# A change to a kernel

A Trainium2 kernel in raw Bass. Each change is traced through the code before it is run; then its result is given, and at the end why.

## The inputs

From the reference program:

~~~python
D_MODEL = 2048
BATCH = 1
SEQ = 256
DEPTH = 2
CHUNK = 64
NORM_EPS = 1e-6
NEG_INF = -1e30
A_HEADS = 16
A_KV_HEADS = 4
A_GROUP = A_HEADS // A_KV_HEADS
A_HEAD_DIM = 64
A_WINDOW = 128
A_WIN_CHUNKS = A_WINDOW // CHUNK
A_BAND = A_WIN_CHUNKS * CHUNK
REL_BUCKETS = 32
REL_MAX_DIST = 128
B_HEADS = 8
B_KEY_DIM = 128
B_VAL_DIM = 128
B_CONV = 4
LRU_WIDTH = D_MODEL
LRU_BLOCKS = 8
LRU_BLOCK_W = LRU_WIDTH // LRU_BLOCKS
LRU_C = 8.0
LRU_CONV = 4
D_FF = 4 * D_MODEL
N_EVEN = (DEPTH + 1) // 2
N_ODD = DEPTH // 2
A_Q = A_HEADS * A_HEAD_DIM
A_KV = A_KV_HEADS * A_HEAD_DIM
B_QK = B_HEADS * B_KEY_DIM
B_V = B_HEADS * B_VAL_DIM
B_CONV_CH = 2 * B_QK + B_V
EVEN_SPLITS = (A_Q, A_KV, A_KV, B_CONV_CH, B_V, B_HEADS, B_HEADS)
EVEN_IN = sum(EVEN_SPLITS)
EVEN_MIX = A_Q + B_V
kernel_name = 'hybrid_swa_gdn_rglru_block'
~~~

The reference program's inputs, by name, type and shape:

~~~text
x: float32 [1, 256, 2048]
norm_g: float32 [2, 4, 2048]
w_in_even: float32 [1, 2048, 5648]
w_out_even: float32 [1, 2048, 2048]
attn_sinks: float32 [1, 16]
rel_bias: float32 [32, 16]
gdn_conv_w: float32 [1, 4, 3072]
gdn_a_log: float32 [1, 8]
gdn_dt_bias: float32 [1, 8]
gdn_norm_g: float32 [1, 128]
w_in_odd: float32 [1, 2048, 4096]
w_out_odd: float32 [1, 2048, 2048]
rec_conv_w: float32 [1, 4, 2048]
rec_conv_b: float32 [1, 2048]
lru_gate_w: float32 [1, 2, 8, 256, 256]
lru_gate_b: float32 [1, 2, 2048]
lru_lambda: float32 [1, 2048]
w_up: float32 [2, 2048, 8192]
w_down: float32 [2, 8192, 2048]
~~~

## The kernel

This version passes the check below. Parts that the changes do not touch are left out, as marked.

~~~python
from contextlib import ExitStack
import concourse.bass as bass
from concourse import mybir
import numpy as np
ALU = mybir.AluOpType
ACT = mybir.ActivationFunctionType
AXX = mybir.AxisListType.X
F32 = mybir.dt.float32
F32R = mybir.dt.float32r
P = 128
T = 256
D = 2048
KT = D // P
EPS = 1e-6
NEG = -1e30
HEADS_A, KV_HEADS, DH = 16, 4, 64
HEADS_B = 8
C = 128
NCH = T // C
HG = 4
FF = 4 * D
LRU_C = 8.0
PAIR = 2
BW = 512
SLOTS = 4
BT = BW // P
EVEN_QKV, EVEN_GATE, EVEN_ATT = 6, 2, 3
PP_IN = D // (P * PAIR)
MLP_PARTS = 2
HT = FF // P // MLP_PARTS
UP_BLOCKS = HT // BT
PP_DOWN = HT // PAIR
MLP_PAIRS = MLP_PARTS * (UP_BLOCKS * PP_IN + (D // BW) * PP_DOWN)
PAIRS_EVEN_IN = (EVEN_QKV + EVEN_GATE + EVEN_ATT) * PP_IN
PAIRS_OUT = (D // BW) * PP_IN
PAIRS_ODD = 4 * PP_IN + 4 * (2 + PP_IN)
TOTAL_PAIRS = PAIRS_EVEN_IN + PAIRS_OUT + MLP_PAIRS + PAIRS_ODD + PAIRS_OUT + MLP_PAIRS
COL_G = 0
COL_CONVB = COL_G + 8 * KT
COL_GN = COL_CONVB + 4 * 24
COL_RCW = COL_GN + 1
COL_RCB = COL_RCW + 4 * KT
COL_GB = COL_RCB + KT
COL_LAM = COL_GB + 2 * KT
NCOLS = COL_LAM + KT
REL = 384
LEVELS = 7
K_ID, K_ONES, K_TRI = 0, P, 2 * P
K_LEV = 3 * P
NCONST = K_LEV + LEVELS * P
def t5_onehot():
    rel = np.arange(REL) - (T - 1)
    n = np.abs(rel)
    large = 8 + (np.log(np.maximum(n, 1).astype(np.float32) / np.float32(8)) / np.float32(np.log(16.0))
                 * np.float32(8)).astype(np.int32)
    b = np.where(rel > 0, 16, 0) + np.where(n < 8, n, np.minimum(large, 15))
    return (np.arange(32)[:, None] == b[None, :]).astype(np.float32)
def shape_constants():
    i = np.arange(P)
    c = np.zeros((P, NCONST), np.float32)
    c[:, K_ID:K_ID + P] = np.eye(P)
    c[:, K_ONES:K_ONES + P] = 1.0
    c[:, K_TRI:K_TRI + P] = i[:, None] <= i[None, :]
    for l in range(LEVELS):
        s = 1 << l
        j, q = i[:, None], i[None, :]
        c[:, K_LEV + l * P:K_LEV + (l + 1) * P] = (q // s == j // s + 1) & (q // (2 * s) == j // (2 * s))
    return c
def trunk(nc, x_d, stream_d, ba_d, cols_d, rows_d, rel_bias_d, const_d, onehot_d, out_d):
    bias_rows_d = nc.dram_tensor("bias_rows", (P, HEADS_A, REL), F32).ap()
    with ExitStack() as ctx:
        def sb(name, shape, dt=F32, where=ctx):
            return where.enter_context(nc.sbuf_tensor(name, shape, dt))
        sems = {}
        def S(name):
            if name not in sems:
                sems[name] = ctx.enter_context(nc.semaphore(name))
            return sems[name]
        ps = ctx.enter_context(nc.psum_tensor("ps", [P, 8, 512], F32))
        raw = sb("raw", [P, SLOTS, PAIR * BW])
# ... lines 81 to 88 left out
        r_post = sb("r_post", [P, T])
        ssq = sb("ssq", [P, BT, T])
        sq = sb("sq", [P, BT, T])
        ident, ones, tri = (con[:, k:k + P] for k in (K_ID, K_ONES, K_TRI))
        def g_col(layer, which, k):
            c0 = COL_G + (layer * 4 + which) * KT
            return cols[:, c0 + k:c0 + k + 1]
        eps_col = sb("eps_col", [P, 1])[:, 0:1]
        even = ExitStack()
# ... lines 98 to 105 left out
        with ExitStack() as tmp:
# ... lines 107 to 114 left out
            X = sb("X", [P, NCH, HG, C], where=tmp)
            XT = sb("XT", [P, NCH, HG, C], where=tmp)
# ... lines 117 to 120 left out
        MT = kb[:, :, :].rearrange("p h (c t) -> p c h t", c=NCH)
# ... lines 122 to 143 left out
            lc = sb("lc", [P, 8, KT], where=tmp)
# ... lines 145 to 147 left out
            ev = sb("ev", [P, BT, T], where=tmp)
        def MT4(c, h):
            return kb[:, :, :].rearrange("p h (c t) -> p (h c) t", c=NCH)[:, HG * c + h]
        UPS = {"up00": 0, "up01": 1, "up10": 2, "up11": 3}
        SECOND = {"down01": 0, "down11": 1}
        block = ctx.enter_context(nc.Block())
        starts, pair0, block0 = {}, 0, 0
        for name, blocks, pairs in (("even_in", 11, PAIRS_EVEN_IN), ("even_out", 4, PAIRS_OUT),
                                    ("up00", UP_BLOCKS, UP_BLOCKS * PP_IN), ("down00", 4, 4 * PP_DOWN),
                                    ("up01", UP_BLOCKS, UP_BLOCKS * PP_IN), ("down01", 4, 4 * PP_DOWN),
                                    ("odd_x", 4, 4 * PP_IN), ("odd_g", 4, 4 * (2 + PP_IN)),
                                    ("odd_out", 4, PAIRS_OUT),
                                    ("up10", UP_BLOCKS, UP_BLOCKS * PP_IN), ("down10", 4, 4 * PP_DOWN),
# ... lines 161 to 166 left out
            def __init__(self, eng, sem):
                self.eng, self.sem, self.n = eng, sem, 0
            def link(self, ins):
                ins.then_inc(self.sem, 1)
                self.n = self.n + 1
                self.eng.wait_ge(self.sem, self.n)
        def fori(eng, chain, count, per, body):
            n0 = chain.n
            with eng.Fori(0, count) as i:
                chain.n = n0 + i * per
                body(i)
            made = chain.n - (n0 + i * per) if False else per
            chain.n = n0 + count * made
        def rep(ap, n):
            return ap.unsqueeze(len(ap.shape)).to_broadcast(list(ap.shape) + [n])
        def tokens(ap):
            return ap.unsqueeze(1).to_broadcast([P, BT, T])
        def tiles(buf, i, n=BT):
            return buf[:, n * i:n * i + n] if isinstance(i, int) else buf[:, bass.ds(n * i, n)]
        def one(buf, i):
            return buf[:, i] if isinstance(i, int) else buf[:, bass.ds(i, 1)].rearrange("p o t -> p (o t)")
        def col(i):
            return cols[:, i:i + 1] if isinstance(i, int) else cols[:, bass.ds(i, 1)]
        def chunked(ap):
            return ap.rearrange("p h (c t) -> p c h t", c=NCH)
        STATS = {"even_pre": 0, "even_post": 1, "mlp0_pre": 2, "mlp0_post": 3,
                 "odd_pre": 4, "odd_post": 5, "mlp1_pre": 6, "mlp1_post": 7}
        PRES = {"even": 0, "mlp0": 1, "odd": 2, "mlp1": 3}
        LAYER = {"even": 0, "mlp0": 0, "odd": 1, "mlp1": 1}
        WHICH = {"even": 0, "mlp0": 2, "odd": 0, "mlp1": 2}
        lam = cols[:, COL_LAM:COL_LAM + KT]
        @block.sync
        def _(sp):
            sp.dma_start(cols[:, :], cols_d).then_inc(S("cols_in"), 16)
            for i in range(SLOTS):
                sp.dma_start(x[:, 4 * i:4 * i + 4], x_d[:, 4 * i:4 * i + 4]).then_inc(S(f"x_in{i}"), 16)
                sp.dma_start(raw[:, i], stream_d[i]).then_inc(S(f"raw_in{i}"), 16)
            with sp.Fori(1, TOTAL_PAIRS // SLOTS) as q:
                for i in range(SLOTS):
                    sp.wait_ge(S("lo_ready"), SLOTS * (q - 1) + i + 1)
                    sp.dma_start(raw[:, i], stream_d[bass.ds(SLOTS * q + i, 1)].rearrange("o p n -> (o p) n")
                                 ).then_inc(S(f"raw_in{i}"), 16)
            for i in range(4):
                sp.wait_ge(S("x_ready"), 3 * KT + 4 * i + 4)
                sp.dma_start(out_d[:, 4 * i:4 * i + 4], x[:, 4 * i:4 * i + 4]).then_inc(S("out_stored"), 16)
            sp.wait_ge(S("out_stored"), 64)
        @block.gpsimd
        def _(pool):
            pool.dma_start(con[:, :], const_d).then_inc(S("con_in"), 16)
            pool.dma_start(ba_w[:, :, :], ba_d).then_inc(S("ba_in"), 16)
            def add_squares(name):
                m = STATS[name]
                for i in range(1, 4):
                    pool.wait_ge(S("squared"), 4 * m + i + 1)
                    if i > 1:
                        pool.wait_ge(S("squares_added"), 3 * m + i - 1)
                    nc.gpsimd.tensor_tensor(ssq[:, :, :], ssq[:, :, :], sq[:, :, :], ALU.add
                                            ).then_inc(S("squares_added"), 1)
            add_squares("even_pre")
            pool.wait_ge(S("even_in_done"), 1)
            pool.dma_start(rows[:, :], rows_d).then_inc(S("rows_in"), 16)
            for g in range(2):
                for l in range(LEVELS):
                    if l == 0:
                        pool.wait_ge(S("at_ready"), g + 1)
                    else:
                        pool.wait_ge(S("p_ready"), 2 * (LEVELS * g + l))
                    if l == 1:
                        pool.wait_ge(S("xt0_ready"), g + 1)
                    mask = con[:, K_LEV + l * P:K_LEV + (l + 1) * P].unsqueeze(1).to_broadcast([P, 2 * HG, C])
                    nc.gpsimd.tensor_tensor(kb[:, :, :].rearrange("p h (c t) -> p (h c) t", c=NCH),
                                            At[:, :, :, :].rearrange("p c h t -> p (c h) t"), mask, ALU.mult
                                            ).then_inc(S("mt_ready"), 1)
            pool.wait_ge(S("gdn_done"), 1)
            pool.dma_start(rows_a[:, :], rows_d).then_inc(S("rows_a_in"), 16)
            pool.dma_start(rel_sb[:, :], rel_bias_d).then_inc(S("rel_in"), 16)
            pool.dma_start(oh_sb[:, :], onehot_d).then_inc(S("rel_in"), 16)
            for j in range(2):
                pool.dma_start(ksw[DH * j:DH * j + DH, :, :], att[DH * (1 - j):DH * (1 - j) + DH, 8:10, :]
                               ).then_inc(S("ksw_in"), 16)
            pool.wait_ge(S("brow_ready"), 1)
            pool.dma_start(bias_rows_d.rearrange("p h m -> h p m"),
                           brow[:, :].unsqueeze(1).to_broadcast([HEADS_A, P, REL])).then_inc(S("bias_stored"), 16)
            pool.wait_ge(S("bias_stored"), 16)
            skew = bass.AP(bias_rows_d.tensor, T - 1 - C, [[HEADS_A * REL - 1, P], [REL, HEADS_A], [1, T]])
            pool.dma_start(bias[:, :, :], skew).then_inc(S("bias_in"), 16)
            for name in list(STATS)[1:]:
                add_squares(name)
        @block.scalar
        def _(act):
            chain = Chain(act, S("act_chain"))
            ACTIVATE = nc.scalar.activation
            def split(q, i):
                s = i % SLOTS
                act.wait_ge(S(f"raw_in{s}"), 16 * (q + i // SLOTS) + 16)
                act.wait_ge(S("slots_free"), SLOTS * q + i + 1)
                ACTIVATE(wH[:, s], raw[:, s].rearrange("p (k n) -> p k n", k=PAIR), ACT.Copy
                         ).then_inc(S("hi_ready"), 1)
            def splits(q, i, a, b):
                for k in range(a, b):
                    split(q, i + SLOTS + k)
            def copy_low(q, done, B, s):
                act.wait_ge(S("slots_free"), SLOTS * q + done + SLOTS)
                ACTIVATE(lowp[:, s], ps[:, 4 * s:4 * s + 4, T:2 * T], ACT.Copy).then_inc(S("low_copied"), 1)
            def square(name, i, src):
                m = STATS[name]
                if i == 0 and m > 0:
                    act.wait_ge(S("sum_ready"), m)
                if i > 1:
                    act.wait_ge(S("squares_added"), 3 * m + i - 1)
                elif i == 1 and m > 0:
                    act.wait_ge(S("squares_added"), 3 * m)
                ACTIVATE(ssq[:, :, :] if i == 0 else sq[:, :, :], src, ACT.Square).then_inc(S("squared"), 1)
            def std(name, out, s):
                m = STATS[name]
                act.wait_ge(S("sum_ready"), m + 1)
                if name.endswith("_post") is False and m > 0:
                    pass
                ACTIVATE(out[:, :], ps[:, 4 * s + 3, 0:T], ACT.Sqrt, scale=1.0 / D, bias=eps_col
                         ).then_inc(S("std_ready"), 1)
            def operand(name):
                n = PRES[name]
                for k in range(KT):
                    if name == "even":
                        act.wait_ge(S(f"x_in{k // 4}"), 16)
                        act.wait_ge(S("cols_in"), 16)
                    else:
                        act.wait_ge(S("x_ready"), KT * (n - 1) + k + 1)
                    ACTIVATE(xs[:, k, 0, :], x[:, k, :], ACT.Copy, scale=g_col(LAYER[name], WHICH[name], k)
                             ).then_inc(S("xH_ready"), 1)
                    if name == "even" and k % 4 == 3:
                        split(0, k // 4)
                for i in range(4):
                    square(name + "_pre", i, x[:, 4 * i:4 * i + 4, :])
            act.wait_ge(S("eps_ready"), 1)
            operand("even")
            def even_block(b, q, s, func_out_of_previous):
                splits(q, 0, 0, 3)
                func_out_of_previous()
                splits(q, 0, 3, PP_IN)
                copy_low(q, PP_IN, b, s)
            def silu(b, out):
                act.wait_ge(S("preact_ready"), b + 1)
                ACTIVATE(out, cv[:, :, :], ACT.Silu).then_inc(S("silu_done"), 1)
            splits(0, 0, 0, PP_IN)
            copy_low(0, PP_IN, 0, 0)
            std("even_pre", r_pre, 1)
            even_block(1, 2, 1, lambda: silu(0, qkv[:, 0:4]))
            def two(i):
                for u in range(2):
                    b = 2 * i + 2 + u
                    even_block(b, 2 * b, u, lambda: silu(b - 1, qkv[:, bass.ds(4 * b - 4, 4)]))
# ... lines 319 to 381 left out
            for kv in range(KV_HEADS):
                act.wait_ge(S("max_ready"), kv + 1)
                for hh in range(4):
                    for c in range(NCH):
                        a, n = (0, C) if c == 0 else (C, 2 * C)
                        u = 4 * c + hh
                        ACTIVATE(sc[:, hh, a:a + n], sc[:, hh, a:a + n], ACT.Exp, bias=sm[:, 1, u:u + 1],
                                 accum_out=sm[:, 2, u:u + 1]).then_inc(S("exp_done"), 1)
                ACTIVATE(sm[:, 3, :], sm[:, 4, :], ACT.Exp).then_inc(S("exp_done"), 1)
                act.wait_ge(S("pt_mm"), 4 * kv + 4)
                ACTIVATE(pT[:, :, :], ps[:, 0:4, 0:3 * C], ACT.Copy).then_inc(S("pt_ready"), 1)
                for i in range(2):
                    act.wait_ge(S("att_o"), 2 * kv + i + 1)
                    ACTIVATE(xs[:, 2 * kv + i, 0, :], ps[:, 4 + i, 0:T], ACT.Copy).then_inc(S("aH_ready"), 1)
            def to_y(name, b, q, pairs, s, last):
                splits(q, 0, 0, pairs if not last else pairs - SLOTS)
                copy_low(q, pairs, 0, s)
            def out_phase(phase, name, pairs, q0, s0, squares=True, ends=False, extra={}):
                for b in range(4):
                    q = q0 + b * pairs // SLOTS
                    for p in range(pairs - SLOTS if ends and b == 3 else pairs):
                        splits(q, 0, p, p + 1)
                        if b == 0 and p in extra:
                            extra[p]()
                    copy_low(q, pairs, 0, (s0 + b) % 2)
                    if squares:
                        if phase in SECOND:
                            act.wait_ge(S("y_ready"), 4 * SECOND[phase] + b + 1)
                        else:
                            act.wait_ge(S("sets_free"), starts[phase][1] + b + 3)
                        square(name + "_post", b, y[:, 4 * b:4 * b + 4])
                if squares:
                    std(name + "_post", r_post, 0)
            def up_phase(phase, name):
                q0, B0 = starts[phase][0] // SLOTS, starts[phase][1]
                n0 = UPS[phase] * UP_BLOCKS
                def block_(b, s):
                    splits(q0 + 2 * b, 0, 0, PP_IN)
                    copy_low(q0 + 2 * b, PP_IN, 0, s)
                    if isinstance(b, int) and b == 0 and UPS[phase] % 2 == 0:
                        std(name + "_pre", r_pre, 1 - s)
                    act.wait_ge(S("relu_done"), n0 + b + 1)
                    ACTIVATE(tiles(hid, b)[:, :, 0, :], ev[:, :, :], ACT.Copy).then_inc(S("hidH"), 1)
                s0 = B0 % 2
                block_(0, s0)
                block_(1, 1 - s0)
                def two_(i):
                    for u in range(2):
                        block_(2 * i + 2 + u, (s0 + u) % 2)
                fori(act, chain, UP_BLOCKS // 2 - 1, 0, two_)
            def phase_args(phase):
                return starts[phase][0] // SLOTS, starts[phase][1] % 2
            out_phase("even_out", "even", PP_IN, *phase_args("even_out"))
            def mlp(l, name, ends):
                operand(name)
                up_phase(f"up{l}0", name)
                out_phase(f"down{l}0", name, PP_DOWN, *phase_args(f"down{l}0"), squares=False)
                up_phase(f"up{l}1", name)
                out_phase(f"down{l}1", name, PP_DOWN, *phase_args(f"down{l}1"), ends=ends)
            mlp(0, "mlp0", False)
            operand("odd")
            act.wait_ge(S("lam_abs"), 1)
            ACTIVATE(lc[:, 5, :], lc[:, 4, :], ACT.Exp, scale=-1.0).then_inc(S("lam_exp"), 1)
            p0, B0 = starts["odd_x"]
            def xb_high(b):
                act.wait_ge(S("xb_ready"), b + 1)
                ACTIVATE(xbs[:, 4 * b:4 * b + 4, 0, :], xb[:, 4 * b:4 * b + 4], ACT.Copy).then_inc(S("xbH"), 1)
            for b in range(4):
                s = (B0 + b) % 2
                for p in range(PP_IN):
                    splits(0, p0 + PP_IN * b + p, 0, 1)
                    if b > 0 and p == 5:
                        xb_high(b - 1)
                copy_low(0, p0 + PP_IN * (b + 1), 0, s)
                if b == 0:
                    std("odd_pre", r_pre, 1 - s)
            p0, B0 = starts["odd_g"]
            def sigmoids(it, u):
                s = (B0 + 3 * it + u) % 2
                act.wait_ge(S("slots_free"), p0 + 10 * it + u + 1 + SLOTS)
                for j in range(4):
                    sig = ACTIVATE(gt[:, u, j], ps[:, 4 * s + j, 0:T], ACT.Sigmoid,
                                   bias=col(COL_GB + KT * (j // 2) + 4 * it + 2 * u + j % 2))
                sig.then_inc(S("gates_out"), 1)
            def decays(it):
                act.wait_ge(S("gates_out"), 2 * it + 3)
                for u in range(2):
                    for j in range(2):
                        c_ = lc[:, 2, 4 * it + 2 * u + j:4 * it + 2 * u + j + 1]
                        ACTIVATE(th[:, u, j], gt[:, u, j], ACT.Tanh, scale=c_)
                        ACTIVATE(av[:, u, j], gt[:, u, j], ACT.Exp, scale=c_).then_inc(S("a_ready"), 1)
                act.wait_ge(S("a_ready"), 4 * it + 4)
                ACTIVATE(qv[:, :, :, :], av[:, :, :, :], ACT.Square).then_inc(S("a_squared"), 1)
            def root(it):
                act.wait_ge(S("q_ready"), it + 1)
                ACTIVATE(qv[:, :, :, :], qv[:, :, :, :], ACT.Sqrt, scale=-1.0).then_inc(S("q_sqrt"), 1)
            def gelu(it):
                act.wait_ge(S("ge_ready"), it + 1)
                ACTIVATE(ge[:, :, :], ge[:, :, :], ACT.Gelu_apprx_tanh).then_inc(S("gelu_done"), 1)
            def hg_high(it):
                act.wait_ge(S("hg_ready"), it + 1)
                ACTIVATE(xbs[:, 4 * it:4 * it + 4, 0, :], hv[:, :, :], ACT.Copy).then_inc(S("hgH"), 1)
# ... lines 484 to 503 left out
        def _(dve):
            chain = Chain(dve, S("dve_chain"))
            link = chain.link
            V = nc.vector
            nc.vector.memset(eps_col, EPS).then_inc(S("eps_ready"), 1)
            dve.sem_inc(S("slots_free"), SLOTS)
            dve.sem_inc(S("sets_free"), 2)
            dve.sem_inc(S("gates_out"), 1)
            nc.vector.memset(zp[:, :, 0:3], 0.0)
            def split(q, i):
                s = i % SLOTS
                dve.wait_ge(S("hi_ready"), SLOTS * q + i + 1)
                V.tensor_tensor(wL[:, s], raw[:, s].rearrange("p (k n) -> p k n", k=PAIR), wH[:, s].bitcast(F32),
                                ALU.subtract).then_inc(S("lo_ready"), 1)
            def splits(q, i, a, b):
                for k in range(a, b):
                    split(q, i + SLOTS + k)
            def add_parts(out, B, s):
                dve.wait_ge(S("low_copied"), B + 1)
                V.tensor_tensor(out, ps[:, 4 * s:4 * s + 4, 0:T], lowp[:, s], ALU.add).then_inc(S("sets_free"), 1)
                dve.wait_ge(S("sets_free"), B + 3)
            def rstd(name, buf):
                dve.wait_ge(S("std_ready"), STATS[name] + 1)
                link(V.reciprocal(buf[:, :], buf[:, :]))
            def operand(name, k):
                dve.wait_ge(S("xH_ready"), KT * PRES[name] + k + 1)
                V.scalar_tensor_tensor(out=xs[:, k, 1, :], in0=x[:, k, :], scalar=g_col(LAYER[name], WHICH[name], k),
                                       in1=xs[:, k, 0, :].bitcast(F32), op0=ALU.mult, op1=ALU.subtract
                                       ).then_inc(S("xL_ready"), 1)
            def post(name, following):
                rstd(name + "_post", r_post)
                for k in range(0, KT + 2, 2):
                    if k < KT:
                        link(V.tensor_tensor(y[:, k:k + 2], y[:, k:k + 2],
                                             r_post[:, :].unsqueeze(1).to_broadcast([P, 2, T]), ALU.mult))
                        for j in range(k, k + 2):
                            V.scalar_tensor_tensor(out=x[:, j, :], in0=y[:, j, :],
                                                   scalar=g_col(LAYER[name], WHICH[name] + 1, j),
                                                   in1=x[:, j, :], op0=ALU.mult, op1=ALU.add
                                                   ).then_inc(S("x_ready"), 1)
                    if k > 0 and following is not None:
                        operand(following, k - 2)
                        operand(following, k - 1)
            def convolve(buf, out, tap_col, k0, bias_col=None, taps=range(4)):
                for tap in taps:
                    for j in range(BT):
                        w = col(tap_col(tap) + k0 + j)
                        src = buf[:, j, tap:tap + T]
                        if tap == 0 and bias_col is None:
                            last = V.tensor_scalar(out[:, j], src, w, None, ALU.mult)
                        elif tap == 0:
                            last = V.tensor_scalar(out[:, j], src, w, col(bias_col + k0 + j), ALU.mult, ALU.add)
                        else:
                            last = V.scalar_tensor_tensor(out=out[:, j], in0=src, scalar=w, in1=out[:, j],
                                                          op0=ALU.mult, op1=ALU.add)
                    if tap < 3:
                        link(last)
                return last
            def log1p(w_, z, p, e, out):
                link(V.tensor_scalar_add(w_, e, 2.0))
                link(V.reciprocal(w_, w_))
                link(V.tensor_tensor(w_, w_, e, ALU.mult))
                link(V.tensor_tensor(z, w_, w_, ALU.mult))
                link(V.tensor_scalar(p, z, 1.0 / 15, None, ALU.mult))
                for k in (13, 11, 9, 7, 5, 3):
                    link(V.scalar_tensor_tensor(out=p, in0=p, scalar=1.0 / k, in1=z, op0=ALU.add, op1=ALU.mult))
                link(V.scalar_tensor_tensor(out=p, in0=p, scalar=1.0, in1=w_, op0=ALU.add, op1=ALU.mult))
                link(V.tensor_scalar(out, p, 2.0, None, ALU.mult))
            for k in range(KT):
                operand("even", k)
                if k % 4 == 3:
                    split(0, k // 4)
            def even_block(b, q, s):
                splits(q, 0, 0, PP_IN)
                if not isinstance(b, int) or b < EVEN_QKV:
                    add_parts(zp[:, :, 3:3 + T], b, s)
                    if isinstance(b, int) and b == 0:
                        rstd("even_pre", r_pre)
                    link(V.tensor_tensor(zp[:, :, 3:3 + T], zp[:, :, 3:3 + T], tokens(r_pre[:, :]), ALU.mult))
                    if not isinstance(b, int) or b > 0:
                        dve.wait_ge(S("silu_done"), b)
                    convolve(zp, cv, lambda tap: COL_CONVB + tap * 24, 4 * b).then_inc(S("preact_ready"), 1)
                elif b < EVEN_QKV + EVEN_GATE:
                    dve.wait_ge(S("silu_done"), b)
                    add_parts(cv[:, :, :], b, s)
                    V.tensor_tensor(cv[:, :, :], cv[:, :, :], tokens(r_pre[:, :]), ALU.mult
                                    ).then_inc(S("preact_ready"), 1)
                else:
                    part = att[:, 4 * (b - 8):4 * (b - 8) + 4]
                    add_parts(part, b, s)
                    link(V.tensor_tensor(part, part, tokens(r_pre[:, :]), ALU.mult))
            even_block(0, 0, 0)
            even_block(1, 2, 1)
            def two(i):
                for u in range(2):
                    b = 2 * i + 2 + u
                    even_block(b, 2 * b, u)
# ... lines 601 to 730 left out
                    V.tensor_tensor(xs[:, 2 * kv + i, 1, :], ps[:, 4 + i, 0:T], xs[:, 2 * kv + i, 0, :].bitcast(F32),
                                    ALU.subtract).then_inc(S("aL_ready"), 1)
            dve.wait_ge(S("aL_ready"), 8)
            def out_phase(phase, pairs, part=0, ends=False, extra={}):
                q0, B0 = starts[phase][0] // SLOTS, starts[phase][1]
                for b in range(4):
                    s = (B0 + b) % 2
                    for p in range(pairs - SLOTS if ends and b == 3 else pairs):
                        if b == 0 and p in extra:
                            extra[p]()
                        splits(q0 + b * pairs // SLOTS, 0, p, p + 1)
                    dst = y[:, 4 * b:4 * b + 4]
                    add_parts(dst if part == 0 else ev[:, :, :], B0 + b, s)
                    if part == 1:
                        V.tensor_tensor(dst, dst, ev[:, :, :], ALU.add).then_inc(S("y_ready"), 1)
                        dve.wait_ge(S("y_ready"), 4 * SECOND[phase] + b + 1)
            def up_phase(phase, name):
                q0, B0 = starts[phase][0] // SLOTS, starts[phase][1]
                n0 = UPS[phase] * UP_BLOCKS
                def block_(b, s):
                    splits(q0 + 2 * b, 0, 0, PP_IN)
                    add_parts(ev[:, :, :], B0 + b, s)
                    if isinstance(b, int) and b == 0 and UPS[phase] % 2 == 0:
                        rstd(name + "_pre", r_pre)
                    link(V.tensor_tensor(ev[:, :, :], ev[:, :, :], tokens(r_pre[:, :]), ALU.mult))
                    V.scalar_tensor_tensor(out=ev[:, :, :], in0=ev[:, :, :], scalar=0.0, in1=ev[:, :, :],
                                           op0=ALU.max, op1=ALU.mult).then_inc(S("relu_done"), 1)
                    dve.wait_ge(S("hidH"), n0 + b + 1)
                    V.tensor_tensor(tiles(hid, b)[:, :, 1, :], ev[:, :, :], tiles(hid, b)[:, :, 0, :].bitcast(F32),
                                    ALU.subtract).then_inc(S("hidL"), 1)
                s0 = B0 % 2
                block_(0, s0)
                block_(1, 1 - s0)
                def two_(i):
                    for u in range(2):
                        block_(2 * i + 2 + u, (s0 + u) % 2)
                fori(dve, chain, UP_BLOCKS // 2 - 1, 2, two_)
            def mlp(l, name, following):
                up_phase(f"up{l}0", name)
                out_phase(f"down{l}0", PP_DOWN)
                up_phase(f"up{l}1", name)
                out_phase(f"down{l}1", PP_DOWN, part=1, ends=following is None)
                post(name, following)
            out_phase("even_out", PP_IN)
            post("even", "mlp0")
            mlp(0, "mlp0", "odd")
            V.memset(zpo[:, :, 0:3], 0.0)
            link(V.tensor_scalar(lc[:, 3, :], lam, -1.0, None, ALU.mult))
            V.tensor_tensor(lc[:, 4, :], lc[:, 3, :], lam, ALU.max).then_inc(S("lam_abs"), 1)
            dve.wait_ge(S("lam_exp"), 1)
            log1p(lc[:, 2, :], lc[:, 6, :], lc[:, 7, :], lc[:, 5, :], lc[:, 4, :])
            link(V.scalar_tensor_tensor(out=lc[:, 4, :], in0=lc[:, 3, :], scalar=0.0, in1=lc[:, 4, :],
# ... lines 783 to 785 left out
            def odd_conv(b, step):
                dst = xb[:, 4 * b:4 * b + 4]
                if step == 0:
                    add_parts(zpo[:, :, 3:3 + T], Bx0 + b, (Bx0 + b) % 2)
                    if b == 0:
                        rstd("odd_pre", r_pre)
                    link(V.tensor_tensor(zpo[:, :, 3:3 + T], zpo[:, :, 3:3 + T], tokens(r_pre[:, :]), ALU.mult))
                if step < 4:
                    last = convolve(zpo, dst, lambda tap: COL_RCW + tap * KT, 4 * b, COL_RCB, taps=[step])
                    if step == 3:
                        last.then_inc(S("xb_ready"), 1)
                else:
                    dve.wait_ge(S("xbH"), b + 1)
                    V.tensor_tensor(xbs[:, 4 * b:4 * b + 4, 1, :], dst, xbs[:, 4 * b:4 * b + 4, 0, :].bitcast(F32),
                                    ALU.subtract).then_inc(S("xbL"), 1)
            CONV_AT = {0: 0, 1: 1, 2: 2, 3: 3, 6: 4}
            for b in range(4):
                for p in range(PP_IN):
                    if b > 0 and p in CONV_AT:
                        odd_conv(b - 1, CONV_AT[p])
                    splits(0, px0 + PP_IN * b + p, 0, 1)
            pg0, Bg0 = starts["odd_g"]
            def gate_branch(it):
                add_parts(ge[:, :, :], Bg0 + it, (Bg0 + 3 * it + 2) % 2)
                V.tensor_tensor(ge[:, :, :], ge[:, :, :], tokens(r_pre[:, :]), ALU.mult).then_inc(S("ge_ready"), 1)
            def gated(it):
                dve.wait_ge(S("gelu_done"), it + 1)
                V.tensor_tensor(hv[:, :, :], hv[:, :, :], ge[:, :, :], ALU.mult).then_inc(S("hg_ready"), 1)
            def hg_low(it):
                dve.wait_ge(S("hgH"), it + 1)
                V.tensor_tensor(xbs[:, 4 * it:4 * it + 4, 1, :], hv[:, :, :],
                                xbs[:, 4 * it:4 * it + 4, 0, :].bitcast(F32), ALU.subtract).then_inc(S("hgL"), 1)
# ... lines 818 to 841 left out
                                                        ALU.mult, ALU.add)
                        link(last)
            odd_tail = {0: lambda: gate_branch(3), 1: lambda: gated(3), 3: lambda: hg_low(3)}
            out_phase("odd_out", PP_IN, extra=odd_tail)
            post("odd", "mlp1")
            mlp(1, "mlp1", None)
        @block.tensor
        def _(pe):
            MM = nc.tensor.matmul
            chain = Chain(pe, S("pe_chain"))
            def pair(q, i, s, k0, operand, first, last, ready=None):
                slot = i % SLOTS
                pe.wait_ge(S("lo_ready"), SLOTS * q + i + 1)
                for kk in range(PAIR):
                    k = k0 + kk
                    if ready is not None:
                        ready(k)
                    xhl = operand[:, k] if isinstance(k, int) else operand[:, bass.ds(k, 1)].rearrange("p o a t -> p (o a) t")
                    for j in range(BT):
                        MM(ps[:, 4 * s + j, :], wH[:, slot, kk, j * P:(j + 1) * P], xhl,
                           start=first and kk == 0, stop=False)
                        mm = MM(ps[:, 4 * s + j, 0:T], wL[:, slot, kk, j * P:(j + 1) * P], xhl[:, 0, :],
                                start=False, stop=last and kk == PAIR - 1)
                mm.then_inc(S("slots_free"), 1)
            def gate_block(it, u, q, i, s, k0):
# ... lines 867 to 879 left out
                mm.then_inc(S("slots_free"), 1)
            def whole_block(q, i0, B, s, pairs, operand, ready=None, stat=None, k0=0):
                pe.wait_ge(S("sets_free"), B + 1)
                for p in range(pairs):
                    if stat is not None and p == pairs - 1:
                        sums(stat, 1 - s)
                    pair(q, i0 + p, s, k0 + PAIR * p, operand, p == 0, p == pairs - 1, ready)
            def sums(name, s):
                m = STATS[name]
                pe.wait_ge(S("squares_added"), 3 * m + 3)
                for j in range(BT):
                    mm = MM(ps[:, 4 * s + 3, 0:T], ones, ssq[:, j], start=j == 0, stop=j == BT - 1)
                mm.then_inc(S("sum_ready"), 1)
            def behind_norm(phase, name, blocks, body_rest):
                pass
            xs_ready = lambda name: (lambda k: pe.wait_ge(S("xL_ready"), KT * PRES[name] + k + 1))
# ... lines 896 to 898 left out
            def two(i):
                whole_block(4 * i + 2, 0, 2 * i + 1, 1, PP_IN, xs)
                whole_block(4 * i + 4, 0, 2 * i + 2, 0, PP_IN, xs)
# ... lines 902 to 907 left out
                    MM(ps[:, 0, 32 * c:32 * c + 16], xs[:, k, 1, C * c:C * c + C], ba_s[:, k, 0], start=False,
                       stop=k == KT - 1)
            for c in range(NCH):
                for j in range(BT):
                    mm = MM(ps[:, 1, c:c + 1], ssq[:, j, C * c:C * c + C], ones[:, 0:1], start=j == 0, stop=j == BT - 1)
            mm.then_inc(S("ba_done"), 1)
            for i in range(4):
                pe.wait_ge(S("qk_squared"), i + 1)
# ... lines 916 to 921 left out
            MM(ps[:, 3, 0:16], tri, tok[:, 13, :], start=True, stop=True)
            MM(ps[:, 3, 16:32], ones, tok[:, 13, :], start=True, stop=True).then_inc(S("gam_mm"), 1)
            pe.wait_ge(S("gam_ready"), 1)
            for g in range(2):
# ... lines 926 to 1036 left out
            def out_phase(phase, pairs, operand, ready, stat=None):
                q0, B0 = starts[phase][0] // SLOTS, starts[phase][1]
                s0 = B0 % 2
                def two_(i):
                    for u in range(2):
                        b = 2 * i + u
                        whole_block(q0 + b * (pairs // SLOTS), 0, B0 + b, (s0 + u) % 2, pairs, operand, ready)
                fori(pe, chain, 2, 0, two_)
                if stat is not None:
                    sums(stat, 0)
            def behind(phase, name, blocks):
                q0, B0 = starts[phase][0] // SLOTS, starts[phase][1]
                s0 = B0 % 2
                whole_block(q0, 0, B0, s0, PP_IN, xs, xs_ready(name), name + "_pre")
                pe.wait_ge(S("std_ready"), STATS[name + "_pre"] + 1)
                whole_block(q0 + 2, 0, B0 + 1, 1 - s0, PP_IN, xs)
                def two_(i):
                    for u in range(2):
                        b = 2 * i + 2 + u
                        whole_block(q0 + 2 * b, 0, B0 + b, (s0 + u) % 2, PP_IN, xs)
                fori(pe, chain, blocks // 2 - 1, 0, two_)
            def up_rest(phase):
                q0, B0 = starts[phase][0] // SLOTS, starts[phase][1]
                s0 = B0 % 2
                def two_(i):
                    for u in range(2):
                        b = 2 * i + u
                        whole_block(q0 + 2 * b, 0, B0 + b, (s0 + u) % 2, PP_IN, xs)
                fori(pe, chain, UP_BLOCKS // 2, 0, two_)
            def hid_ready(phase):
                return lambda k: pe.wait_ge(S("hidL"), UPS[phase] * UP_BLOCKS + k // BT + 1) if k % BT == 0 else None
            def mlp(l, name):
                behind(f"up{l}0", name, UP_BLOCKS)
                out_phase(f"down{l}0", PP_DOWN, hid, hid_ready(f"up{l}0"))
                up_rest(f"up{l}1")
                out_phase(f"down{l}1", PP_DOWN, hid, hid_ready(f"up{l}1"), name + "_post")
# ... lines 1073 to 1078 left out
            def gates(it, q, i0, sA):
                gate_block(it, 0, q, i0, sA, 4 * it)
                gate_block(it, 1, q, i0 + 1, 1 - sA, 4 * it + 2)
                pe.wait_ge(S("gates_out"), 2 * it + 2)
                whole_block(q, i0 + 2, Bg0 + it, sA, PP_IN, xs)
            def two_gates(i):
                gates(2 * i, qg0 + 5 * i, 0, Bg0 % 2)
                gates(2 * i + 1, qg0 + 5 * i, 10, (Bg0 + 1) % 2)
# ... lines 1087 to 1091 left out
def kernel(**inputs):
# ... lines 1093 to 1095 left out
    def by_tile(w):
        return w.reshape(-1, P).T
    def stream(w):
        k, n = w.shape
        return w.reshape(k // (PAIR * P), PAIR, P, n // BW, BW).transpose(3, 0, 2, 1, 4).reshape(-1, P, PAIR * BW)
    we = a["w_in_even"][0]
    nqkv = EVEN_QKV * BW
    even = np.concatenate([we[:, 1536:1536 + nqkv + 1024], we[:, :1536]], axis=1)
# ... lines 1104 to 1107 left out
    def mlp(l):
        for h in range(MLP_PARTS):
            f = slice(h * HT * P, (h + 1) * HT * P)
            parts.append(stream(a["w_up"][l][:, f]))
            parts.append(stream(a["w_down"][l][f]))
# ... lines 1113 to 1118 left out
    arrays = {
# ... lines 1120 to 1124 left out
        "row_params": np.tile(np.concatenate([a["gdn_dt_bias"][0], a["gdn_a_log"][0], a["attn_sinks"][0]]), (P, 1)),
# ... lines 1126 to 1132 left out
    args = [nc.dram_tensor(n, v.shape, mybir.dt.from_np(v.dtype), kind="ExternalInput").ap()
            for n, v in arrays.items()]
    args.append(nc.dram_tensor("out_t", (P, KT, T), F32, kind="ExternalOutput").ap())
# ... lines 1136 to 1139 left out
~~~

## The check

Each version is built for the chip and then run in the instruction-level simulator with its race detector on. The run must end, and the outputs must be finite and agree with the reference within bounds. A version can fail by a data race, a semaphore race, a deadlock, NaN or inf, wrong values, a read of memory that it has not written, or a refusal by the build. The simulator fills memory that was never written with NaN and refuses most reads of bytes that still belong to an earlier tile.

## Change 1, to the kernel above

~~~diff
--- before.py
+++ after.py
@@ -148,6 +148,10 @@
             ev = sb("ev", [P, BT, T], where=tmp)
         def MT4(c, h):
             return kb[:, :, :].rearrange("p h (c t) -> p (h c) t", c=NCH)[:, HG * c + h]
+        EARLY = KT // 2 - 2
+        FIRST_SPLITS = {1: (0,), 3: (1,), 5: (2, 3)}
+        def first_split(phase, b):
+            return EARLY if phase in ("up00", "up10") and isinstance(b, int) and b == 0 else 0
         UPS = {"up00": 0, "up01": 1, "up10": 2, "up11": 3}
         SECOND = {"down01": 0, "down11": 1}
         block = ctx.enter_context(nc.Block())
@@ -200,7 +204,8 @@
             sp.dma_start(cols[:, :], cols_d).then_inc(S("cols_in"), 16)
             for i in range(SLOTS):
                 sp.dma_start(x[:, 4 * i:4 * i + 4], x_d[:, 4 * i:4 * i + 4]).then_inc(S(f"x_in{i}"), 16)
-                sp.dma_start(raw[:, i], stream_d[i]).then_inc(S(f"raw_in{i}"), 16)
+                for j in ((0, 1), (2, 3), (), ())[i]:
+                    sp.dma_start(raw[:, j], stream_d[j]).then_inc(S(f"raw_in{j}"), 16)
             with sp.Fori(1, TOTAL_PAIRS // SLOTS) as q:
                 for i in range(SLOTS):
                     sp.wait_ge(S("lo_ready"), SLOTS * (q - 1) + i + 1)
@@ -216,10 +221,10 @@
             pool.dma_start(ba_w[:, :, :], ba_d).then_inc(S("ba_in"), 16)
             def add_squares(name):
                 m = STATS[name]
-                for i in range(1, 4):
+                for i in (1, 2):
                     pool.wait_ge(S("squared"), 4 * m + i + 1)
                     if i > 1:
-                        pool.wait_ge(S("squares_added"), 3 * m + i - 1)
+                        pool.wait_ge(S("squares_added"), 2 * m + 1)
                     nc.gpsimd.tensor_tensor(ssq[:, :, :], ssq[:, :, :], sq[:, :, :], ALU.add
                                             ).then_inc(S("squares_added"), 1)
             add_squares("even_pre")
@@ -273,9 +278,7 @@
                 if i == 0 and m > 0:
                     act.wait_ge(S("sum_ready"), m)
                 if i > 1:
-                    act.wait_ge(S("squares_added"), 3 * m + i - 1)
-                elif i == 1 and m > 0:
-                    act.wait_ge(S("squares_added"), 3 * m)
+                    act.wait_ge(S("squares_added"), 2 * m + i - 1)
                 ACTIVATE(ssq[:, :, :] if i == 0 else sq[:, :, :], src, ACT.Square).then_inc(S("squared"), 1)
             def std(name, out, s):
                 m = STATS[name]
@@ -284,7 +287,7 @@
                     pass
                 ACTIVATE(out[:, :], ps[:, 4 * s + 3, 0:T], ACT.Sqrt, scale=1.0 / D, bias=eps_col
                          ).then_inc(S("std_ready"), 1)
-            def operand(name):
+            def operand(name, q):
                 n = PRES[name]
                 for k in range(KT):
                     if name == "even":
@@ -294,12 +297,14 @@
                         act.wait_ge(S("x_ready"), KT * (n - 1) + k + 1)
                     ACTIVATE(xs[:, k, 0, :], x[:, k, :], ACT.Copy, scale=g_col(LAYER[name], WHICH[name], k)
                              ).then_inc(S("xH_ready"), 1)
-                    if name == "even" and k % 4 == 3:
-                        split(0, k // 4)
-                for i in range(4):
-                    square(name + "_pre", i, x[:, 4 * i:4 * i + 4, :])
+                    for j in FIRST_SPLITS.get(k, ()) if name == "even" else ():
+                        split(0, j)
+                    if k % 2 == 1 and k > 4:
+                        splits(q, 0, k // 2 - 2, k // 2 - 1)
+                    if k % 4 == 3:
+                        square(name + "_pre", k // 4, x[:, k - 3:k + 1, :])
             act.wait_ge(S("eps_ready"), 1)
-            operand("even")
+            operand("even", 0)
             def even_block(b, q, s, func_out_of_previous):
                 splits(q, 0, 0, 3)
                 func_out_of_previous()
@@ -308,7 +313,7 @@
             def silu(b, out):
                 act.wait_ge(S("preact_ready"), b + 1)
                 ACTIVATE(out, cv[:, :, :], ACT.Silu).then_inc(S("silu_done"), 1)
-            splits(0, 0, 0, PP_IN)
+            splits(0, 0, EARLY, PP_IN)
             copy_low(0, PP_IN, 0, 0)
             std("even_pre", r_pre, 1)
             even_block(1, 2, 1, lambda: silu(0, qkv[:, 0:4]))
@@ -399,7 +404,9 @@
             def out_phase(phase, name, pairs, q0, s0, squares=True, ends=False, extra={}):
                 for b in range(4):
                     q = q0 + b * pairs // SLOTS
-                    for p in range(pairs - SLOTS if ends and b == 3 else pairs):
+                    own = pairs - SLOTS if ends and b == 3 else pairs
+                    final = squares and b == 3 and not ends
+                    for p in range(own - final):
                         splits(q, 0, p, p + 1)
                         if b == 0 and p in extra:
                             extra[p]()
@@ -412,11 +419,13 @@
                         square(name + "_post", b, y[:, 4 * b:4 * b + 4])
                 if squares:
                     std(name + "_post", r_post, 0)
+                    if not ends:
+                        splits(q, 0, pairs - 1, pairs)
             def up_phase(phase, name):
                 q0, B0 = starts[phase][0] // SLOTS, starts[phase][1]
                 n0 = UPS[phase] * UP_BLOCKS
                 def block_(b, s):
-                    splits(q0 + 2 * b, 0, 0, PP_IN)
+                    splits(q0 + 2 * b, 0, first_split(phase, b), PP_IN)
                     copy_low(q0 + 2 * b, PP_IN, 0, s)
                     if isinstance(b, int) and b == 0 and UPS[phase] % 2 == 0:
                         std(name + "_pre", r_pre, 1 - s)
@@ -433,25 +442,26 @@
                 return starts[phase][0] // SLOTS, starts[phase][1] % 2
             out_phase("even_out", "even", PP_IN, *phase_args("even_out"))
             def mlp(l, name, ends):
-                operand(name)
+                operand(name, starts[f"up{l}0"][0] // SLOTS)
                 up_phase(f"up{l}0", name)
                 out_phase(f"down{l}0", name, PP_DOWN, *phase_args(f"down{l}0"), squares=False)
                 up_phase(f"up{l}1", name)
                 out_phase(f"down{l}1", name, PP_DOWN, *phase_args(f"down{l}1"), ends=ends)
             mlp(0, "mlp0", False)
-            operand("odd")
-            act.wait_ge(S("lam_abs"), 1)
-            ACTIVATE(lc[:, 5, :], lc[:, 4, :], ACT.Exp, scale=-1.0).then_inc(S("lam_exp"), 1)
+            operand("odd", starts["odd_x"][0] // SLOTS)
             p0, B0 = starts["odd_x"]
             def xb_high(b):
                 act.wait_ge(S("xb_ready"), b + 1)
                 ACTIVATE(xbs[:, 4 * b:4 * b + 4, 0, :], xb[:, 4 * b:4 * b + 4], ACT.Copy).then_inc(S("xbH"), 1)
             for b in range(4):
                 s = (B0 + b) % 2
-                for p in range(PP_IN):
+                for p in range(EARLY if b == 0 else 0, PP_IN):
                     splits(0, p0 + PP_IN * b + p, 0, 1)
                     if b > 0 and p == 5:
                         xb_high(b - 1)
+                    if b == 1 and p == 1:
+                        act.wait_ge(S("lam_abs"), 1)
+                        ACTIVATE(lc[:, 5, :], lc[:, 4, :], ACT.Exp, scale=-1.0).then_inc(S("lam_exp"), 1)
                 copy_low(0, p0 + PP_IN * (b + 1), 0, s)
                 if b == 0:
                     std("odd_pre", r_pre, 1 - s)
@@ -530,8 +540,10 @@
                 V.scalar_tensor_tensor(out=xs[:, k, 1, :], in0=x[:, k, :], scalar=g_col(LAYER[name], WHICH[name], k),
                                        in1=xs[:, k, 0, :].bitcast(F32), op0=ALU.mult, op1=ALU.subtract
                                        ).then_inc(S("xL_ready"), 1)
-            def post(name, following):
+            def post(name, following, q):
                 rstd(name + "_post", r_post)
+                if following is not None:
+                    splits(q, -1, 0, 1)
                 for k in range(0, KT + 2, 2):
                     if k < KT:
                         link(V.tensor_tensor(y[:, k:k + 2], y[:, k:k + 2],
@@ -544,6 +556,8 @@
                     if k > 0 and following is not None:
                         operand(following, k - 2)
                         operand(following, k - 1)
+                        if k > 4:
+                            splits(q, 0, k // 2 - 3, k // 2 - 2)
             def convolve(buf, out, tap_col, k0, bias_col=None, taps=range(4)):
                 for tap in taps:
                     for j in range(BT):
@@ -571,10 +585,12 @@
                 link(V.tensor_scalar(out, p, 2.0, None, ALU.mult))
             for k in range(KT):
                 operand("even", k)
-                if k % 4 == 3:
-                    split(0, k // 4)
+                for j in FIRST_SPLITS.get(k, ()):
+                    split(0, j)
+                if k % 2 == 1 and k > 4:
+                    splits(0, 0, k // 2 - 2, k // 2 - 1)
             def even_block(b, q, s):
-                splits(q, 0, 0, PP_IN)
+                splits(q, 0, EARLY if isinstance(b, int) and b == 0 else 0, PP_IN)
                 if not isinstance(b, int) or b < EVEN_QKV:
                     add_parts(zp[:, :, 3:3 + T], b, s)
                     if isinstance(b, int) and b == 0:
@@ -731,11 +747,12 @@
                     V.tensor_tensor(xs[:, 2 * kv + i, 1, :], ps[:, 4 + i, 0:T], xs[:, 2 * kv + i, 0, :].bitcast(F32),
                                     ALU.subtract).then_inc(S("aL_ready"), 1)
             dve.wait_ge(S("aL_ready"), 8)
-            def out_phase(phase, pairs, part=0, ends=False, extra={}):
+            def out_phase(phase, pairs, part=0, before_norm=False, ends=False, extra={}):
                 q0, B0 = starts[phase][0] // SLOTS, starts[phase][1]
                 for b in range(4):
                     s = (B0 + b) % 2
-                    for p in range(pairs - SLOTS if ends and b == 3 else pairs):
+                    own = pairs - SLOTS if ends and b == 3 else pairs
+                    for p in range(own - (b == 3 and before_norm and not ends)):
                         if b == 0 and p in extra:
                             extra[p]()
                         splits(q0 + b * pairs // SLOTS, 0, p, p + 1)
@@ -748,7 +765,7 @@
                 q0, B0 = starts[phase][0] // SLOTS, starts[phase][1]
                 n0 = UPS[phase] * UP_BLOCKS
                 def block_(b, s):
-                    splits(q0 + 2 * b, 0, 0, PP_IN)
+                    splits(q0 + 2 * b, 0, first_split(phase, b), PP_IN)
                     add_parts(ev[:, :, :], B0 + b, s)
                     if isinstance(b, int) and b == 0 and UPS[phase] % 2 == 0:
                         rstd(name + "_pre", r_pre)
@@ -769,11 +786,12 @@
                 up_phase(f"up{l}0", name)
                 out_phase(f"down{l}0", PP_DOWN)
                 up_phase(f"up{l}1", name)
-                out_phase(f"down{l}1", PP_DOWN, part=1, ends=following is None)
-                post(name, following)
-            out_phase("even_out", PP_IN)
-            post("even", "mlp0")
+                out_phase(f"down{l}1", PP_DOWN, part=1, before_norm=True, ends=following is None)
+                post(name, following, starts["odd_x"][0] // SLOTS)
+            out_phase("even_out", PP_IN, before_norm=True)
+            post("even", "mlp0", starts["up00"][0] // SLOTS)
             mlp(0, "mlp0", "odd")
+            splits(starts["odd_x"][0] // SLOTS, 0, EARLY, PP_IN)
             V.memset(zpo[:, :, 0:3], 0.0)
             link(V.tensor_scalar(lc[:, 3, :], lam, -1.0, None, ALU.mult))
             V.tensor_tensor(lc[:, 4, :], lc[:, 3, :], lam, ALU.max).then_inc(S("lam_abs"), 1)
@@ -800,8 +818,8 @@
                                     ALU.subtract).then_inc(S("xbL"), 1)
             CONV_AT = {0: 0, 1: 1, 2: 2, 3: 3, 6: 4}
             for b in range(4):
-                for p in range(PP_IN):
-                    if b > 0 and p in CONV_AT:
+                for p in range(PP_IN if b > 0 else 0):
+                    if p in CONV_AT:
                         odd_conv(b - 1, CONV_AT[p])
                     splits(0, px0 + PP_IN * b + p, 0, 1)
             pg0, Bg0 = starts["odd_g"]
@@ -842,8 +860,8 @@
                                                         ALU.mult, ALU.add)
                         link(last)
             odd_tail = {0: lambda: gate_branch(3), 1: lambda: gated(3), 3: lambda: hg_low(3)}
-            out_phase("odd_out", PP_IN, extra=odd_tail)
-            post("odd", "mlp1")
+            out_phase("odd_out", PP_IN, before_norm=True, extra=odd_tail)
+            post("odd", "mlp1", starts["up10"][0] // SLOTS)
             mlp(1, "mlp1", None)
         @block.tensor
         def _(pe):
@@ -886,9 +904,12 @@
                     pair(q, i0 + p, s, k0 + PAIR * p, operand, p == 0, p == pairs - 1, ready)
             def sums(name, s):
                 m = STATS[name]
-                pe.wait_ge(S("squares_added"), 3 * m + 3)
+                pe.wait_ge(S("squares_added"), 2 * m + 2)
                 for j in range(BT):
-                    mm = MM(ps[:, 4 * s + 3, 0:T], ones, ssq[:, j], start=j == 0, stop=j == BT - 1)
+                    MM(ps[:, 4 * s + 3, 0:T], ones, ssq[:, j], start=j == 0, stop=False)
+                pe.wait_ge(S("squared"), 4 * m + 4)
+                for j in range(BT):
+                    mm = MM(ps[:, 4 * s + 3, 0:T], ones, sq[:, j], start=False, stop=j == BT - 1)
                 mm.then_inc(S("sum_ready"), 1)
             def behind_norm(phase, name, blocks, body_rest):
                 pass
@@ -908,8 +929,9 @@
                     MM(ps[:, 0, 32 * c:32 * c + 16], xs[:, k, 1, C * c:C * c + C], ba_s[:, k, 0], start=False,
                        stop=k == KT - 1)
             for c in range(NCH):
-                for j in range(BT):
-                    mm = MM(ps[:, 1, c:c + 1], ssq[:, j, C * c:C * c + C], ones[:, 0:1], start=j == 0, stop=j == BT - 1)
+                for j in range(2 * BT):
+                    half = (ssq, sq)[j // BT][:, j % BT, C * c:C * c + C]
+                    mm = MM(ps[:, 1, c:c + 1], half, ones[:, 0:1], start=j == 0, stop=j == 2 * BT - 1)
             mm.then_inc(S("ba_done"), 1)
             for i in range(4):
                 pe.wait_ge(S("qk_squared"), i + 1)
~~~

### Trace

1. Diff in order.
   - Adds `EARLY` = 16//2-2 = 6, `FIRST_SPLITS` and `first_split`.
   - sync: raw slots 0..3 load behind x parts 0 and 1; semaphores `raw_in*`.
   - pool: two adds per norm instead of three; `squares_added` becomes 2 per norm.
   - ACT `square`: new thresholds, and the i==1 wait is gone.
   - ACT `operand`: weight splits and squares are interleaved with the xs copies.
   - ACT `out_phase`: the last split moves behind `std`; `up_phase` and odd_x start later; the `lam_exp` activation moves to b==1, p==1.
   - DVE `post`, even operand loop, `even_block`, `out_phase`, `up_phase`, odd_x: the same shifts.
   - PE `sums` and the ba statistic read `ssq` and `sq` (bank 4s+3, bank 1).

2. Initial loads. `for j in ((0, 1), (2, 3), (), ())[i]` issues raw 0,1 at i=0, raw 2,3 at i=1, none afterwards. Each `raw_in{j}` gets one 16, as before. The later loop waits `lo_ready >= SLOTS*(q-1)+i+1`, unchanged, and each slot has its own semaphore. Settled.

3. Square counts. For norm m, pool i=1 waits `squared >= 4m+2`, and i=2 waits 4m+3 and `squares_added >= 2m+1`. ACT square 2 waits 2m+1, so sq is overwritten only after add 1 completed; square 3 waits 2m+2, after add 2. The end value 2m+2 is what `sums` waits for. At m=7 these are squared 30, 31, 32 and added 15, 16. The counts agree.

4. Can square 1 of norm m overwrite sq while something still reads it? The removed line was `squares_added >= 3*m`. Square 0 precedes it on ACT and waits `sum_ready >= m`. That increment sits on the last MM over sq, after PE waited for both adds and for `squared`. Matmuls complete in program order per the Trainium skill's tensor engine page, so sum_ready m covers PE's and pool's reads. For m=0 nothing came before. The dropped wait is covered.

5. `sums` values. Bank 4s+3 gets start=True at the first ssq matmul, then three without, then four over sq with start=False and stop at the last. The PSUM page's rule gives clear-and-overwrite, then accumulation. No other matmul enters that bank in between, since PE is in order. Total = sq0+sq1+sq2 in ssq, plus sq3 in sq: all 16 tiles. The ba statistic does the same over 8 steps per c; column 1's start clears bits but not column 0's finished data. Correct sums.

6. Does ba read sq before a later writer? PE has already waited for `squared >= 4`, so the bytes are written. The ACT code around `qk_squared` is left out; whether it writes sq before `ba_done` is not visible, and no guess is made. The printed next writer is even_post, whose first write of `sq` comes after the evacuation of even_out's first two blocks.

7. Deadlock in the first block? ACT at k=1 does split 0, k=3 split 1, k=5 splits 2, 3 and then `splits(q,0,0,1)` = split 4. That waits raw_in0 >= 32 (reload after lo_ready 1) and slots_free >= 5, which is 4 plus PE pair 0. Pair 0 needs lo_ready 1 and xL 0,1; DVE makes both by k=1. Middle: k=9 does split 6, slots_free 7, so pair 2, xL 4,5 and lo_ready 3; DVE does split 2 at k=5 before its own split 4. Last: k=15 does split 9, slots_free 10, so pair 5, xL 10,11 and lo_ready 6, made at DVE k=7. `sums` stands only before pair 7, and all four squares come before ACT's splits 10 and 11, where 11 needs pair 7. No cycle.

8. Do the counts match? k=5,7,..,15 gives six splits, i = 4..9, and `EARLY..PP_IN` adds 10 and 11. DVE's even loop has the same six, and its `even_block` starts at 6. Every index is split once on both engines.

9. Deferred split at phase end. ACT even_out b=3 has q = q0+6, seven splits, then after std `split(q, 11)`, index 4q0+35. The next phase starts at 4q0+32, so this is its pair 3. DVE's `splits(q,-1,0,1)` is split(q,3), waiting hi_ready 4q+4: the same pair and slot 3. For down01, pairs=16: q0+12 and i=19 give 4q0+67 against start 4q0+64, again pair 3. `copy_low` of b=3 needs only pairs already split. ACT std waits sum_ready, which PE reaches without pair 3 of the next phase. down00 has squares=False and before_norm=False, so both defer nothing. down11 has ends=True, final False, following None: neither defers. ACT's odd_out call is left out; the pairing on the DVE side is printed.

10. `post` with early splits. At DVE k=6, x 6,7 and operands 4,5 are issued, then split index 4q+4. ACT at k=5 needs x_ready 5 (made at DVE k=4) and slots_free 4q+5, pair 0, whose xL 0,1 came at DVE k=2. At k=16, split 4q+9 needs ACT k=15, x_ready 15 from k=14, and pair 5 with xL 10,11 from k=12. Six splits, k=6..16, match `first_split` = 6. ACT k=11's square 2 waits on pool, which depends only on squares 0 and 1. It flows.

11. odd_x. Starts: 88, 120, 184, 248, 312, 376, so q = 94 exactly. ACT does 6 in `operand`, then p=6,7, copy_low and std. DVE does the deferred one, six in `post`, then `splits(94,0,6,8)`, reaching lo_ready 388. It then raises `lam_abs` and blocks on `lam_exp`. Can ACT reach that activation? At b=1, p=0 and 1 need slots_free 389 and 390, pairs 8 and 9 of the phase; their lo_ready 385 and 386 exist, sets_free B0+2 exists, and std_ready comes from ACT before. So `lam_exp` fires. The DVE loop then starts at b=1, range 0 for b=0, and resumes with index 388. The possible circular wait is broken by DVE running the deferred split and the six in `post` first.

12. Bank hazards. `sums` writes bank 3 of set 1-s, whose previous block was evacuated before `post`, on which the squares depend. The std_post read of bank 3 precedes std_ready, hence r_post, hence xL_ready, which pair 0 waits for before any MM. Also x is rewritten only in the next `post`, after the squares. Ordered.

13. Forecast: every counted wait is reachable and each new read has a prior writer. The riskiest new access is PE's read of `sq`, closed by `pe.wait_ge(S("squared"), 4 * m + 4)` before it and `act.wait_ge(S("sum_ready"), m)` after it. The residual risk is the unseen user of sq around `qk_squared`. A pass is expected.

Verdict before the run: it passes the check (chance of passing: 86 in 100).

### Result

The version failed with a data race.

~~~text
PsumBankConflict: PSUM bank conflict (core 0): Activation READ(ps) and the earlier PE WRITE(ps) both use PSUM bank 3, partitions 0-31, and nothing orders them: the earlier instruction is PE instruction #2679 and engine Activation is only synchronized with PE instructions through #2675.
Prior Instruction I-7915 :  PE Matmult out=[dt.float32@ps_set+1536:[[4096, 128], [1, 256]]] in=[dt.float32@ssq_set+768:[[1024, 128], [1, 256]], dt.float32@con_set+128:[[1280, 128], [1, 128]]] start_tensor_calc=False stop_tensor_calc=False tile_size=(128, 128) tile_position=(0, 0) 
Current Instruction I-909 : ACT Activation wait:S[slots_free]>=124 out=[dt.float32@lowp_set:[[2048, 128], [1, 1024]]] in=[dt.float32@ps_set+256:[[4096, 128], [512, 4], [1, 256]], 0, 1, 0] func=ActivationFunctionType.Copy  update:S[low_copied]++1
~~~

## Trying a fix

ACT's `copy_low` for block 3 of even_out waits for 4*28+8+4 = 124 and reads banks 0 to 3. It is ordered only through PE #2675, likely pair 119's last matmul; PE #2679 is the fourth `ssq` matmul of `sums(stat, 0)`, in bank 3. Formerly `sums` needed the third pool add, hence square 3, which ACT issues after `copy_low` and `sets_free` (or `y_ready`). Change 1 waits there only for `2 * m + 2`, which squares 0 to 2 supply, so `start=j == 0` can also overwrite block 3's high part before `add_parts` reads it. Step 12 treated only the pre sums. With the sum left in this bank, the repair must hold the first matmul until both readers finish. `squared` at `4 * m + 4` covers both and, placed in `sums`, mends every post norm.

~~~diff
--- before.py
+++ after.py
@@ -906,7 +906,7 @@
                 m = STATS[name]
                 pe.wait_ge(S("squares_added"), 2 * m + 2)
+                pe.wait_ge(S("squared"), 4 * m + 4)
                 for j in range(BT):
                     MM(ps[:, 4 * s + 3, 0:T], ones, ssq[:, j], start=j == 0, stop=False)
-                pe.wait_ge(S("squared"), 4 * m + 4)
                 for j in range(BT):
                     mm = MM(ps[:, 4 * s + 3, 0:T], ones, sq[:, j], start=False, stop=j == BT - 1)
~~~

Square 3 follows `copy_low` on ACT and waits for DVE's evacuation, so its increment orders both reads before the first sum matmul. PE already waited for the same count inside `sums`, with no increment in between, so no new cycle or changed count arises. The two pool adds and the PE sum over `sq` remain. The residual risk is a fault in odd_x, the left-out odd_out call or a later norm that this early stop hid; a pass is likely. Chance of passing: 90 in 100.

The patched version passed the check.

The run confirms that the conflict is gone and that no other fault showed; the patched version was not run on a chip. The patch cures the fault with more order than needed. All `ssq` matmuls now wait for square 3, in the pre norms too, so their overlap with it is given up. For the post sums, `sets_free` at B0 + 6 in PE's `out_phase` would cover both reads by the code; that form was not run. The matmuls over `sq` remain.

## Why change 1 failed

The deciding rule is the simulator's bank conflict; the Trainium skill's PSUM page says that PE and ScalarE on one bank and quadrant at once raise an error on the chip. Before the change, the wait for `3 * m + 3` protected these lines. In addition, by the code, `start=j == 0` can overwrite columns 0 to T before `add_parts` reads them, so a chip would likely be harmed (not run).

The trace in hindsight. Step 12 went wrong. It treated `sums` as writing "set 1-s, whose previous block was evacuated before `post`". That describes the `_pre` call in `whole_block`. The `_post` call is `sums(stat, 0)` in PE's `out_phase`, and its set was never compared with that of block 3. Only the std_post read was examined, not the write before it.

The printed block list gives B0 = 11 for `even_out`, and `(s0 + u) % 2` gives set 0 for b = 3. Step 3 had already listed what each count rests on. Asking what square 3 had protected leads to `copy_low(q, pairs, 0, (s0 + b) % 2)` and to the `sets_free` wait just before the square.

Step 5's statement that no other matmul enters the bank was true of PE's order, but it left out the ACT and DVE reads still due there. Step 13 therefore placed the residual risk wrongly, in an unseen user of `sq` alone. The split and semaphore counts of steps 7 to 11 hold when recounted on the printed lines. Step 4 claims slightly too much. `sum_ready` covers the reads of `sq` by pool and by `sums`, but the ba statistic reads `sq` later on PE, after the increment for `even_pre`. Those reads are ordered before `even_post`'s squares by the `sets_free` wait on `even_out`'s blocks, as step 6 indicates, so dropping the i==1 wait did no harm there.

To carry over. When a change lets an operation start on an earlier semaphore count, list everything the old count also ordered, including evacuation of the PSUM bank that the operation writes. Compute the bank parity separately for each call site.
